# A change to a kernel

A Trainium2 kernel in Tile. Each change is traced through the code before it is run; then its result is given, and at the end why.

## The inputs

From the reference program:

~~~python
D_MODEL = 1024
BATCH = 1
SEQ = 256
DEPTH = 4
N_MIXERS = 3
N_A = (DEPTH + 2) // 3
N_B = (DEPTH + 1) // 3
N_C = DEPTH // 3
CONV_KERNEL = 31
DA_HEADS = 8
DA_HEAD_DIM = 64
Q_BLOCK = 128
GMLP_FFN = 6 * D_MODEL
GMLP_HALF = GMLP_FFN // 2
GMLP_GROUPS = 4
CHUNK = 128
FFN_DIM = ((8 * D_MODEL // 3 + 127) // 128) * 128
FFN_CONV = 3
ALPHA = (2 * DEPTH) ** 0.25
BETA = (8 * DEPTH) ** -0.25
LN_EPS = 1e-5
RMS_EPS = 1e-5
kernel_name = "hybrid_conv_diffattn_gmlp_deepnorm"
_first_inputs = setup_inputs
_narrow_inputs = setup_inputs
~~~

The reference program's inputs, by name, type and shape:

~~~text
x: float32 [1, 256, 1024]
a_w_in: float32 [2, 1024, 2048]
a_b_in: float32 [2, 2048]
a_w_dw: float32 [2, 31, 1024]
a_b_dw: float32 [2, 1024]
a_ln_g: float32 [2, 1024]
a_ln_b: float32 [2, 1024]
a_w_out: float32 [2, 1024, 1024]
a_b_out: float32 [2, 1024]
b_w_qkv: float32 [1, 1024, 3072]
b_lq1: float32 [1, 64]
b_lk1: float32 [1, 64]
b_lq2: float32 [1, 64]
b_lk2: float32 [1, 64]
b_subln_g: float32 [1, 128]
b_w_o: float32 [1, 1024, 1024]
c_w_in: float32 [1, 1024, 6144]
c_b_in: float32 [1, 6144]
c_ln_g: float32 [1, 3072]
c_ln_b: float32 [1, 3072]
c_w_s: float32 [1, 4, 128, 128]
c_b_s: float32 [1, 4, 128]
c_w_out: float32 [1, 3072, 1024]
c_b_out: float32 [1, 1024]
f_w_up: float32 [4, 1024, 5632]
f_b_up: float32 [4, 5632]
f_w_dw: float32 [4, 3, 5632]
f_b_dw: float32 [4, 5632]
f_w_down: float32 [4, 2816, 1024]
f_b_down: float32 [4, 1024]
ln_mix_g: float32 [4, 1024]
ln_mix_b: float32 [4, 1024]
ln_ffn_g: float32 [4, 1024]
ln_ffn_b: float32 [4, 1024]
~~~

## The kernel

This version passes the check below. Lines that stand in the diff are not repeated here, as marked.

~~~python
import math
from contextlib import ExitStack
import concourse.bass as bass
import concourse.tile as tile
from concourse import mybir
from concourse.masks import make_identity
from concourse._compat import with_exitstack
F32 = mybir.dt.float32
F32R = mybir.dt.float32r
BF16 = mybir.dt.bfloat16
AF = mybir.ActivationFunctionType
ALU = mybir.AluOpType
AX = mybir.AxisListType
P = 128
D = 1024
T = 256
KT = D // P
DEPTH = 4
F = 2816
NPAIR = F // 256
KW = 31
PAD = KW - 1
HEADS = 8
# ... lines 24 to 30 stand in the diff
    pe, dve, act, pool = nc.tensor, nc.vector, nc.scalar, nc.gpsimd
    const = ctx.enter_context(tc.tile_pool(name="const", bufs=1))
    wpool = ctx.enter_context(tc.tile_pool(name="wpool", bufs=4))
    vecs = ctx.enter_context(tc.tile_pool(name="vecs", bufs=1))
    small = ctx.enter_context(tc.tile_pool(name="small", bufs=8))
    accp = ctx.enter_context(tc.tile_pool(name="accp", bufs=1, space=bass.MemoryType.PSUM))
    mmp = ctx.enter_context(tc.tile_pool(name="mmp", bufs=4, space=bass.MemoryType.PSUM))
    ident = const.tile([P, P], F32, name="ident")
    make_identity(nc, ident)
    neghalf = const.tile([P, 1], F32, name="neghalf")
    pool.memset(neghalf, -0.5)
    def bank():
        return mmp.tile([P, 512], F32, name="mm", tag="mm")
    def acc_bank(t, h):
# ... lines 45 to 50 stand in the diff
        return raw
# ... lines 52 to 59 stand in the diff
    def unit_cols(w, c0, n=256, k0=0, kn=KT):
        return halves(load(cols(w, c0, n, k0, kn), kn, n), kn, n)
    def unit_rows(w, k0):
        return halves(load(w[k0 * P:(k0 + 2) * P, :].rearrange("(k p) n -> p k n", p=P), 2, D), 2, D)
    def split(dst_h, dst_l, raw):
        act.activation(out=dst_h, in_=raw, func=AF.Identity)
        dve.tensor_tensor(out=dst_l, in0=raw, in1=dst_h.bitcast(F32), op=ALU.subtract)
    def mm3(ps, lh, ll, rh, rl, start, stop):
        pe.matmul(out=ps, lhsT=lh, rhs=rh, start=start, stop=False)
        pe.matmul(out=ps, lhsT=lh, rhs=rl, start=False, stop=False)
        pe.matmul(out=ps, lhsT=ll, rhs=rh, start=False, stop=stop)
    def bcast(vec, n, name, pool_=None, bufs=None):
# ... lines 72 to 84 stand in the diff
    def rstd_of(var, eps, scale=1.0):
        ve = small.tile([P, 1], F32, name="ve")
        dve.tensor_scalar(out=ve, in0=var, scalar1=scale, scalar2=eps, op0=ALU.mult, op1=ALU.add)
        rs = small.tile([P, 1], F32, name="rs")
        pool.tensor_tensor(out=rs, in0=ve, in1=neghalf, op=ALU.pow)
        return rs
    def stats_of(chunks):
        st = small.tile([P, len(chunks), 6], F32, name="bnst", tag=f"bnst{len(chunks)}")
        for c, ap in enumerate(chunks):
            dve.bn_stats(out=st[:, c, :], in_=ap)
        mv = small.tile([P, 2], F32, name="mv")
        dve.bn_aggr(out=mv, in_=st)
        return mv, rstd_of(mv[:, 1:2], EPS)
    xa = [const.tile([P, D], F32, name=f"xa{t}") for t in range(2)]
# ... lines 99 to 127 stand in the diff
            s = slice(h * 512, (h + 1) * 512)
            dve.tensor_tensor(out=x[:, s], in0=acc[t][h], in1=x[:, s], op=ALU.add)
        mv, rs = stats_of([x[:, :512], x[:, 512:]])
# ... lines 131 to 149 stand in the diff
            for h in range(2):
# ... lines 151 to 169 stand in the diff
                hp = p.tile([P, T + 2], F32, name="hp", tag="hp", bufs=4)
                pool.memset(hp[:, 0:2], 0.0)
                act.activation(out=hp[:, 2:], in_=ps[:, :T], func=AF.Identity, bias=b_up[:, c:c + 1])
                act.activation(out=yy, in_=ps[:, :T].rearrange("p (t n) -> p t n", t=2), func=AF.Identity, scale=w2[:, c:c + 1], bias=cb[:, c:c + 1])
                for d, w_ in ((1, w1), (0, w0)):
                    dve.scalar_tensor_tensor(out=yy, in0=hp[:, d:d + T].rearrange("p (t n) -> p t n", t=2), scalar=w_[:, c:c + 1], in1=yy, op0=ALU.mult, op1=ALU.add)
            def up(pr):
                y = [p.tile([P, 2, 2, P], F32, name=f"y{s}", tag=f"y{s}") for s in range(2)]
                if pr == 0:
                    raws = [load(cols(wu, s * F), KT, 256) for s in range(2)]
                    bks = [[bank() for n in range(2)] for s in range(2)]
# ... lines 181 to 298 stand in the diff
                lk = bcast(ins["b_lk" + n][j], 64, "lk" + n, p, 1)
                dve.tensor_tensor(out=lq, in0=lq, in1=lk, op=ALU.mult)
                e = p.tile([P, 1], F32, name="le" + n, tag="le" + n, bufs=1)
                dve.reduce_sum(out=e, in_=lq, axis=AX.X)
                act.activation(out=e, in_=e, func=AF.Exp)
                es.append(e)
            nlam = p.tile([P, 1], F32, name="nlam", tag="nlam", bufs=1)
            dve.tensor_tensor(out=nlam, in0=es[0], in1=es[1], op=ALU.subtract)
            dve.tensor_scalar(out=nlam, in0=nlam, scalar1=lam_init, scalar2=-1.0, op0=ALU.add, op1=ALU.mult)
# ... lines 308 to 323 stand in the diff
            oh = p.tile([P, 2, HEADS, P], F32R, name="oh", tag="oh", bufs=1)
            ol = p.tile([P, 2, HEADS, P], F32R, name="ol", tag="ol", bufs=1)
            cnt = [0]
# ... lines 327 to 355 stand in the diff
                mx = small.tile([P, 2], F32, name="mx")
                dve.reduce_max(out=mx, in_=sv, axis=AX.X)
                dve.tensor_scalar(out=mx, in0=mx, scalar1=-0.125, scalar2=None, op0=ALU.mult)
                sm = small.tile([P, 2], F32, name="sm")
                for c in range(2):
                    act.activation(out=s[:, c, 0:nk], in_=s[:, c, 0:nk], func=AF.Exp, scale=0.125, bias=mx[:, c:c + 1], accum_out=sm[:, c:c + 1])
                rc = small.tile([P, 2], F32, name="rc")
                dve.reciprocal(out=rc, in_=sm)
                dve.tensor_tensor(out=rc[:, 1:2], in0=rc[:, 1:2], in1=nlam, op=ALU.mult)
# ... lines 365 to 377 stand in the diff
                sq = p.tile([P, P], F32, name="sq", tag="sq")
                ss = small.tile([P, 1], F32, name="ss")
# ... lines 380 to 460 stand in the diff
                    for t in range(2):
                        pe.matmul(out=sv[:, (2 * t + n) * P:(2 * t + n + 1) * P], lhsT=v[t][:, c * P:(c + 1) * P], rhs=wsT[:, c // 6, :], start=True, stop=True)
                gi = pr // 3
                sb = p.tile([P, 4, P], F32, name="sb", tag="sb", bufs=1)
                dve.tensor_tensor(out=sb, in0=sv.rearrange("p (m t) -> p m t", t=P), in1=bs[:, gi:gi + 1, :].broadcast_to([P, 4, P]), op=ALU.add)
# ... lines 466 to 508 stand in the diff
        "f_w_up", "f_b_up", "f_w_dw", "f_b_dw", "f_w_down", "f_b_down",
        "ln_mix_g", "ln_mix_b", "ln_ffn_g", "ln_ffn_b"]
def kernel(**inputs):
    import numpy as _np
    import concourse.bacc as _bacc
    from concourse.bass_utils import run_bass_kernel_spmd as _run
    nc = _bacc.Bacc("TRN2", target_bir_lowering=False, num_devices=1)
    arrays, aps = {}, {}
    for name in _INS:
        a = _np.ascontiguousarray(inputs[name])
        arrays[f"in_{name}_dram"] = a
# ... lines 520 to 525 stand in the diff
~~~

## The check

Each version is built for the chip and then run in the instruction-level simulator with its race detector on. The run must end, and the outputs must be finite and agree with the reference within bounds. A version can fail by a data race, a semaphore race, a deadlock, NaN or inf, wrong values, a read of memory that it has not written, or a refusal by the build. The simulator fills memory that was never written with NaN and refuses most reads of bytes that still belong to an earlier tile. Tile gives a tile its slot at its first write; tiles of one tag take their slots in the order in which the code first writes them, while other ready work may be reordered; a deadlock over slots is found when the kernel is built.

## Change 1, to the kernel above

~~~diff
--- before.py
+++ after.py
@@ -24,7 +24,8 @@
 HALF = 3072
 ALPHA = (2 * DEPTH) ** 0.25
 EPS = 1e-5
-PE_TAPS = 8
+PE_TAPS = 10
+PE_TAPS_LAST = (10, 18)
 @with_exitstack
 def trunk(ctx: ExitStack, tc: tile.TileContext, ins, out):
     nc = tc.nc
@@ -45,6 +46,7 @@
         return accp.tile([P, 512], F32, name=f"acc{t}{h}", tag=f"acc{t}{h}")
     def accs():
         return [[acc_bank(t, h) for h in range(2)] for t in range(2)]
+    order = {}
     def load(src, a, b):
         raw = wpool.tile([P, a, b], F32, name="raw", tag="raw")
         nc.sync.dma_start(out=raw, in_=src)
@@ -52,8 +54,11 @@
     def halves(raw, a, b):
         hi = wpool.tile([P, a, b], F32R, name="whi", tag="whi")
         lo = wpool.tile([P, a, b], F32R, name="wlo", tag="wlo")
-        act.activation(out=hi, in_=raw, func=AF.Identity)
-        dve.tensor_tensor(out=lo, in0=raw, in1=hi.bitcast(F32), op=ALU.subtract)
+        with ExitStack() as st:
+            for ins_ in order.values():
+                st.enter_context(tc.issue_after(ins_))
+            act.activation(out=hi, in_=raw, func=AF.Identity)
+            dve.tensor_tensor(out=lo, in0=raw, in1=hi.bitcast(F32), op=ALU.subtract)
         return hi, lo
     def cols(w, c0, n=256, k0=0, kn=KT):
         return w[k0 * P:(k0 + kn) * P, c0:c0 + n].rearrange("(k p) n -> p k n", p=P)
@@ -72,13 +77,17 @@
         t = (pool_ or vecs).tile([P, n], F32, name=name, tag=name, bufs=bufs)
         nc.sync.dma_start(out=t, in_=vec.rearrange("(o n) -> o n", o=1).broadcast_to([P, n]))
         return t
-    def rows_to_cols(dst, srcs):
+    def load_rows(srcs):
+        tiles = []
+        for src in srcs:
+            t = vecs.tile([P, P], F32, name="prow", tag="prow", bufs=6)
+            nc.sync.dma_start(out=t[:src.shape[0], :], in_=src)
+            tiles.append((t, src.shape[0]))
+        return tiles
+    def to_cols(dst, tiles, ps=None):
         n0 = 0
-        ps = bank()
-        for src in srcs:
-            r = src.shape[0]
-            t = vecs.tile([P, P], F32, name="prow", tag="prow", bufs=2)
-            nc.sync.dma_start(out=t[:r, :], in_=src)
+        ps = ps or bank()
+        for t, r in tiles:
             pe.transpose(out=ps[:, n0:n0 + r], in_=t[:r, :], identity=ident[:r, :r])
             n0 += r
         dve.tensor_copy(dst[:, :n0], ps[:, :n0])
@@ -99,29 +108,25 @@
     xT = const.tile([P, 2, KT, P], F32, name="xT")
     xT_h = const.tile([P, 2, KT, P], F32R, name="xT_h")
     xT_l = const.tile([P, 2, KT, P], F32R, name="xT_l")
-    def to_channels(t, raw):
-        pss = []
+    def to_channels(t, lv):
         for q in range(2):
-            ps = bank()
+            ps = bank() if t == 0 else acc_bank(0, q)
             psv = ps.rearrange("p (k n) -> p k n", k=4)
             for k in range(4):
                 pe.transpose(out=psv[:, k, :], in_=xa[t][:, (4 * q + k) * P:(4 * q + k + 1) * P], identity=ident)
             sl = (slice(None), t, slice(4 * q, 4 * q + 4))
-            if raw:
-                if q:
-                    act.activation(out=xT[sl], in_=psv, func=AF.Identity)
-                else:
-                    dve.tensor_copy(xT[sl], psv)
-            pss.append((xT[sl] if raw else psv, xT_h[sl], xT_l[sl]))
-        return pss
-    def split_channels(pss):
-        for src, h, l in pss:
-            split(h, l, src)
-    def residual(t, nb):
-        if nb is None:
+            if q:
+                order["act"] = act.activation(out=xT[sl], in_=psv, func=AF.Identity).ins
+            else:
+                order["dve"] = dve.tensor_copy(xT[sl], psv).ins
+        if lv["halves"]:
+            for q in range(2):
+                sl = (slice(None), t, slice(4 * q, 4 * q + 4))
+                split(xT_h[sl], xT_l[sl], xT[sl])
+        if lv["nb"] is None:
             dve.tensor_scalar(out=xa[t], in0=xa[t], scalar1=ALPHA, scalar2=None, op0=ALU.mult)
         else:
-            dve.scalar_tensor_tensor(out=xa[t], in0=xa[t], scalar=ALPHA, in1=nb, op0=ALU.mult, op1=ALU.add)
+            dve.scalar_tensor_tensor(out=xa[t], in0=xa[t], scalar=ALPHA, in1=lv["nb"], op0=ALU.mult, op1=ALU.add)
     def layer_norm(t, acc, lv):
         x = xa[t]
         for h in range(2):
@@ -131,19 +136,38 @@
         for h in range(2):
             s = slice(h * 512, (h + 1) * 512)
             dve.scalar_tensor_tensor(out=x[:, s], in0=x[:, s], scalar=mv[:, 0:1], in1=lv["g"][:, s], op0=ALU.subtract, op1=ALU.mult)
-            dve.scalar_tensor_tensor(out=x[:, s], in0=x[:, s], scalar=rs, in1=lv["b"][:, s], op0=ALU.mult, op1=ALU.add)
+        for h in range(2):
+            s = slice(h * 512, (h + 1) * 512)
+            order["dve"] = dve.scalar_tensor_tensor(out=x[:, s], in0=x[:, s], scalar=rs, in1=lv["b"][:, s], op0=ALU.mult, op1=ALU.add).ins
             if lv["last"]:
                 nc.sync.dma_start(out=out[0, t * P:(t + 1) * P, s], in_=x[:, s])
-        if not lv["last"]:
-            pss = to_channels(t, lv["raw"])
-            split_channels(pss)
-            residual(t, lv["nb"])
-    def col_mm(ps, wt_, n, t, x, k, start, stop):
-        pe.matmul(out=ps[:, t * P:(t + 1) * P], lhsT=wt_[:, k, n * P:(n + 1) * P], rhs=x[:, t, k, :], start=start, stop=stop)
-    def proj_cols(ps, wh, wl, n):
+    def finish(acc, lv, steps):
+        for s in steps[0]:
+            s()
+        layer_norm(0, acc, lv)
+        for n, s in enumerate(steps[1]):
+            if n == 3 and not lv["last"]:
+                to_channels(0, lv)
+            s()
+        if len(steps[1]) < 4 and not lv["last"]:
+            to_channels(0, lv)
+        layer_norm(1, acc, lv)
+        return lambda: to_channels(1, lv)
+    def proj_cols(ps, ws, n):
+        wh, wl = ws
         for k in range(KT):
             mm3(ps[:, :T], wh[:, k, n * P:(n + 1) * P], wl[:, k, n * P:(n + 1) * P],
                 xT_h[:, :, k, :], xT_l[:, :, k, :], k == 0, k == KT - 1)
+    def proj_cols_f32(ps, w, n, t):
+        for k in range(KT):
+            pe.matmul(out=ps[:, t * P:(t + 1) * P], lhsT=w[:, k, n * P:(n + 1) * P], rhs=xT[:, t, k, :], start=k == 0, stop=k == KT - 1)
+    def proj_tokens(ps, ws, t):
+        for k in range(KT):
+            wh, wl = ws[k // 4]
+            mm3(ps, xT_h[:, t, k, :], xT_l[:, t, k, :], wh[:, k % 4, :], wl[:, k % 4, :], k == 0, k == KT - 1)
+    def proj_tokens_f32(ps, ws, t):
+        for k in range(KT):
+            pe.matmul(out=ps, lhsT=xT[:, t, k, :], rhs=ws[k // 4][:, k % 4, :], start=k == 0, stop=k == KT - 1)
     def proj_rows(acc, t, hh, hl, ws, kl, k0, nk):
         wh, wl = ws
         for k in range(2):
@@ -151,19 +175,21 @@
                 hs = slice(h * 512, (h + 1) * 512)
                 mm3(acc[t][h], hh[:, t, kl + k, :], hl[:, t, kl + k, :], wh[:, k, hs], wl[:, k, hs], k0 + k == 0, k0 + k == nk - 1)
     def ffn_params(i):
-        prm = vecs.tile([P, 264], F32, name="prm", tag="prm", bufs=2)
         bu = ins["f_b_up"][i].rearrange("(r c) -> r c", c=P)
         bd = ins["f_b_dw"][i].rearrange("(r c) -> r c", c=P)
         wd = ins["f_w_dw"][i].rearrange("k (r c) -> k r c", c=P)
-        rows_to_cols(prm, [bu, bd, wd[0], wd[1], wd[2]])
-        cb = prm[:, 220:264]
-        dve.tensor_tensor(out=cb, in0=prm[:, 176:220], in1=prm[:, 0:44], op=ALU.mult)
-        dve.tensor_tensor(out=cb, in0=cb, in1=prm[:, 44:88], op=ALU.add)
-        return [prm[:, 44 * k:44 * (k + 1)] for k in range(6)]
-    def ffn(i, prm, lv):
+        rows = load_rows([bu, bd, wd[0], wd[1], wd[2]])
+        def turned():
+            prm = vecs.tile([P, 264], F32, name="prm", tag="prm", bufs=2)
+            to_cols(prm, rows)
+            cb = prm[:, 220:264]
+            dve.tensor_tensor(out=cb, in0=prm[:, 176:220], in1=prm[:, 0:44], op=ALU.mult)
+            dve.tensor_tensor(out=cb, in0=cb, in1=prm[:, 44:88], op=ALU.add)
+            return [prm[:, 44 * k:44 * (k + 1)] for k in range(6)]
+        return turned
+    def ffn(i, prm, lv, turn, nxt):
         with tc.tile_pool(name=f"ffn{i}", bufs=2) as p:
             b_up, _, w0, w1, w2, cb = prm
-            acc = accs()
             wu, wdn = ins["f_w_up"][i], ins["f_w_down"][i]
             pend = []
             def taps(ps, c, yy):
@@ -181,118 +207,182 @@
                     for t in range(2):
                         for s in range(2):
                             for n in range(2):
-                                for k in range(KT):
-                                    col_mm(bks[s][n], raws[s], n, t, xT, k, k == 0, k == KT - 1)
+                                proj_cols_f32(bks[s][n], raws[s], n, t)
+                        if t == 0:
+                            turn()
                     for s in range(2):
                         for n in range(2):
                             taps(bks[s][n], s * 22 + n, y[s][:, :, n, :])
                 else:
                     for s in range(2):
-                        hi, lo = unit_cols(wu, s * F + pr * 256)
+                        ws = unit_cols(wu, s * F + pr * 256)
                         for n in range(2):
                             ps = bank()
-                            proj_cols(ps, hi, lo, n)
+                            proj_cols(ps, ws, n)
                             taps(ps, s * 22 + pr * 2 + n, y[s][:, :, n, :])
                 act.activation(out=y[0], in_=y[0], func=AF.Silu)
                 dve.tensor_tensor(out=y[0], in0=y[0], in1=y[1], op=ALU.mult)
-                hh = p.tile([P, 2, 2, P], F32R, name="hh", tag="hh", bufs=4)
-                hl = p.tile([P, 2, 2, P], F32R, name="hl", tag="hl", bufs=4)
+                hh = p.tile([P, 2, 2, P], F32R, name="hh", tag="hh", bufs=5)
+                hl = p.tile([P, 2, 2, P], F32R, name="hl", tag="hl", bufs=5)
                 split(hh, hl, y[0])
                 pend.append((pr, hh, hl))
-            def down(items):
-                ws = [unit_rows(wdn, 2 * pr) for pr, _, _ in items]
-                for t in range(2):
-                    for (pr, hh, hl), w in zip(items, ws):
-                        proj_rows(acc, t, hh, hl, w, 0, 2 * pr, 22)
-                    if items[-1][0] == NPAIR - 1:
-                        layer_norm(t, acc, lv)
+            def down(pr, hh, hl, w, t):
+                proj_rows(acc, t, hh, hl, w, 0, 2 * pr, 22)
             for pr in range(NPAIR):
                 up(pr)
-                if pr >= 2 and pr < NPAIR - 1:
-                    down([pend.pop(0)])
-            down(pend)
-    def proj_out(hh, hl, w, lv):
-        acc = accs()
-        ws = [unit_rows(w, 2 * q) for q in range(4)]
-        for t in range(2):
-            for q in range(4):
-                proj_rows(acc, t, hh, hl, ws[q], 2 * q, 2 * q, KT)
-            layer_norm(t, acc, lv)
+                if pr == 0:
+                    acc = accs()
+                if pr == 3 and nxt:
+                    nxt = nxt()
+                if pr == 6 and nxt:
+                    nxt = nxt()
+                if pr >= 3 and pr < NPAIR - 1:
+                    it = pend.pop(0)
+                    w = unit_rows(wdn, 2 * it[0])
+                    for t in range(2):
+                        down(*it, w, t)
+            its = [(*it, unit_rows(wdn, 2 * it[0])) for it in pend]
+            return finish(acc, lv, [[lambda it=it, t=t: down(*it, t) for it in its] for t in range(2)]), nxt
     def conv_params(j):
-        prm = vecs.tile([P, 40 + KW * 8], F32, name="cprm", tag="cprm", bufs=1)
         rws = [ins["a_b_in"][j].rearrange("(r c) -> r c", c=P)] + \
               [ins[n][j].rearrange("(r c) -> r c", c=P) for n in ("a_b_dw", "a_ln_g", "a_ln_b")]
         wrow = ins["a_w_dw"][j].rearrange("k (r c) -> (k r) c", c=P)
-        rows_to_cols(prm, rws + [wrow[0:124], wrow[124:248]])
-        return prm
-    def conv(j, prm, lv):
+        rows = load_rows(rws + [wrow[0:124], wrow[124:248]])
+        def turned(ps=None):
+            prm = vecs.tile([P, 40 + KW * 8], F32, name="cprm", tag="cprm")
+            to_cols(prm, rows, ps)
+            return prm
+        return turned
+    def conv_weights(j, pr):
+        return [load(cols(ins["a_w_in"][j], s * D + pr * 256), KT, 256) for s in (1, 0)]
+    def conv(j, prm, lv, turn, nxt, w_first):
         with tc.tile_pool(name=f"conv{j}", bufs=2) as p:
-            b_in, b_dw, lg, lb, wt = prm[:, 0:16], prm[:, 16:24], prm[:, 24:32], prm[:, 32:40], prm[:, 40:]
             hp = p.tile([P, KT, PAD + T], F32, name="chp", tag="chp", bufs=1)
             pool.memset(hp[:, :, 0:PAD], 0.0)
             cv = p.tile([P, KT, T], F32, name="cv", tag="cv", bufs=1)
-            win = ins["a_w_in"][j]
-            def tap(c, k):
-                return hp[:, c, k:k + T], wt[:, k * 8 + c:k * 8 + c + 1]
-            for pr in range(4):
-                wa, wg = load(cols(win, pr * 256), KT, 256), load(cols(win, D + pr * 256), KT, 256)
-                bks = [[bank() for s in range(2)] for n in range(2)]
+            wout = ins["a_w_out"][j]
+            def project(pr, ws=None):
+                ws = ws or conv_weights(j, pr)
+                bks = [[acc_bank(n, s) if pr == 1 else bank() for s in range(2)] for n in range(2)]
                 for t in range(2):
-                    for n in range(2):
-                        for s, w_ in ((1, wg), (0, wa)):
-                            for k in range(KT):
-                                col_mm(bks[n][s], w_, n, t, xT, k, k == 0, k == KT - 1)
+                    for n, s in ((0, 0), (1, 0), (0, 1), (1, 1)) if pr == 0 and t == 0 else ((0, 0), (0, 1), (1, 0), (1, 1)):
+                        proj_cols_f32(bks[n][s], ws[s], n, t)
+                    if pr == 0 and t == 0:
+                        turn()
+                return bks
+            b0 = project(0, w_first)
+            if callable(prm):
+                prm = prm(acc_bank(1, 1))
+            b_in, b_dw, lg, lb, wt = prm[:, 0:16], prm[:, 16:24], prm[:, 24:32], prm[:, 32:40], prm[:, 40:]
+            def glu(pr, bks):
                 for n in range(2):
                     c = 2 * pr + n
                     sg = p.tile([P, T], F32, name="sg", tag="sg")
-                    act.activation(out=sg, in_=bks[n][1][:, :T], func=AF.Sigmoid, bias=b_in[:, 8 + c:9 + c])
-                    dve.scalar_tensor_tensor(out=hp[:, c, PAD:], in0=bks[n][0][:, :T], scalar=b_in[:, c:c + 1], in1=sg, op0=ALU.add, op1=ALU.mult)
-                for k in range(PE_TAPS, KW):
+                    act.activation(out=sg, in_=bks[n][0][:, :T], func=AF.Sigmoid, bias=b_in[:, 8 + c:9 + c])
+                    dve.scalar_tensor_tensor(out=hp[:, c, PAD:], in0=bks[n][1][:, :T], scalar=b_in[:, c:c + 1], in1=sg, op0=ALU.add, op1=ALU.mult)
+            def w_tap(c, k):
+                return wt[:, k * 8 + c:k * 8 + c + 1]
+            def dve_taps(pr, k0, k1, t0=0, t1=T, first=PE_TAPS):
+                for k in range(k0, k1):
                     for c in (2 * pr, 2 * pr + 1):
-                        y = cv[:, c, :]
-                        x_, w_ = tap(c, k)
-                        if k == PE_TAPS:
-                            dve.tensor_scalar(out=y, in0=x_, scalar1=w_, scalar2=b_dw[:, c:c + 1], op0=ALU.mult, op1=ALU.add)
+                        y, x_ = cv[:, c, t0:t1], hp[:, c, k + t0:k + t1]
+                        if k == first:
+                            dve.tensor_scalar(out=y, in0=x_, scalar1=w_tap(c, k), scalar2=b_dw[:, c:c + 1], op0=ALU.mult, op1=ALU.add)
                         else:
-                            dve.scalar_tensor_tensor(out=y, in0=x_, scalar=w_, in1=y, op0=ALU.mult, op1=ALU.add)
-            tm = [[acc_bank(t, h) for h in range(2)] for t in range(2)]
+                            dve.scalar_tensor_tensor(out=y, in0=x_, scalar=w_tap(c, k), in1=y, op0=ALU.mult, op1=ALU.add)
             def region(c, t):
                 return tm[t][c // 4][:, (c % 4) * P:(c % 4 + 1) * P]
-            for c in range(KT):
-                for k in range(PE_TAPS):
-                    dg = p.tile([P, P], F32, name="dg", tag="dg", bufs=16)
-                    act.activation(out=dg, in_=ident, func=AF.Identity, scale=wt[:, k * 8 + c:k * 8 + c + 1])
-                    for t in range(2):
-                        pe.matmul(out=region(c, t), lhsT=hp[:, c, k + t * P:k + (t + 1) * P], rhs=dg, start=c % 4 == 0 and k == 0, stop=False)
-            for c in range(KT):
+            def pe_taps(pr, k0, k1, ts=(0, 1)):
+                for k in range(k0, k1):
+                    for c in (2 * pr, 2 * pr + 1):
+                        dg = p.tile([P, P], F32, name="dg", tag="dg", bufs=12)
+                        act.activation(out=dg, in_=ident, func=AF.Identity, scale=w_tap(c, k))
+                        for t in ts:
+                            pe.matmul(out=region(c, t), lhsT=hp[:, c, k + t * P:k + (t + 1) * P], rhs=dg, start=c % 4 == 0 and k == 0, stop=False)
+            def add_rest(pr, t):
+                for c in (2 * pr, 2 * pr + 1):
+                    pe.matmul(out=region(c, t), lhsT=cv[:, c, t * P:(t + 1) * P], rhs=ident, start=False, stop=c % 4 == 3)
+            n0, n1 = PE_TAPS_LAST
+            KM = (PE_TAPS + KW) // 2
+            glu(0, b0)
+            dve_taps(0, PE_TAPS, KM)
+            b1 = project(1)
+            glu(1, b1)
+            dve_taps(0, KM, KW)
+            tm = accs()
+            dve_taps(1, PE_TAPS, KM)
+            b2 = project(2)
+            nxt = nxt()
+            glu(2, b2)
+            dve_taps(1, KM, KW)
+            pe_taps(0, 0, PE_TAPS)
+            pe_taps(1, 0, PE_TAPS)
+            b3 = project(3)
+            dve_taps(2, PE_TAPS, KM)
+            glu(3, b3)
+            nxt = nxt()
+            ws = [unit_rows(wout, 0)]
+            dve_taps(2, KM, KW)
+            pe_taps(2, 0, PE_TAPS)
+            pe_taps(3, 0, n0)
+            ws.append(unit_rows(wout, 2))
+            for pr in range(3):
                 for t in range(2):
-                    pe.matmul(out=region(c, t), lhsT=cv[:, c, t * P:(t + 1) * P], rhs=ident, start=False, stop=c % 4 == 3)
+                    add_rest(pr, t)
+            dve_taps(3, n0, KW, 0, P, n0)
+            add_rest(3, 0)
             z = [p.tile([P, D], F32, name=f"z{t}", tag=f"z{t}", bufs=1) for t in range(2)]
-            sw = p.tile([P, 2, KT, P], F32, name="sw", tag="sw", bufs=1)
             hh = p.tile([P, 2, KT, P], F32R, name="chh", tag="chh", bufs=1)
             hl = p.tile([P, 2, KT, P], F32R, name="chl", tag="chl", bufs=1)
             def normalise(t):
                 mv, rs = stats_of([tm[t][0], tm[t][1]])
                 for h in range(2):
-                    dve.tensor_scalar(out=z[t][:, h * 512:(h + 1) * 512], in0=tm[t][h], scalar1=mv[:, 0:1], scalar2=rs, op0=ALU.subtract, op1=ALU.mult)
+                    order["dve"] = dve.tensor_scalar(out=z[t][:, h * 512:(h + 1) * 512], in0=tm[t][h], scalar1=mv[:, 0:1], scalar2=rs, op0=ALU.subtract, op1=ALU.mult).ins
+            def activate(t):
                 for q in range(2):
                     ps = bank()
                     for n in range(4):
                         pe.transpose(out=ps[:, n * P:(n + 1) * P], in_=z[t][:, (4 * q + n) * P:(4 * q + n + 1) * P], identity=ident)
+                    sw = p.tile([P, 4, P], F32, name="sw", tag="sw")
                     for n in range(4):
                         c = 4 * q + n
-                        act.activation(out=sw[:, t, c, :], in_=ps[:, n * P:(n + 1) * P], func=AF.Silu, scale=lg[:, c:c + 1], bias=lb[:, c:c + 1])
+                        act.activation(out=sw[:, n, :], in_=ps[:, n * P:(n + 1) * P], func=AF.Silu, scale=lg[:, c:c + 1], bias=lb[:, c:c + 1])
                     sl = (slice(None), t, slice(4 * q, 4 * q + 4))
-                    split(hh[sl], hl[sl], sw[sl])
-            for t in range(2):
-                normalise(t)
-            proj_out(hh, hl, ins["a_w_out"][j], lv)
-    def attention(li, j, lv):
+                    split(hh[sl], hl[sl], sw)
+            normalise(0)
+            pe_taps(3, n0, n1, (1,))
+            dve_taps(3, n1, KW, P, T, n1)
+            activate(0)
+            add_rest(3, 1)
+            normalise(1)
+            ws += [unit_rows(wout, 4), unit_rows(wout, 6)]
+            acc = accs()
+            def step(t, q):
+                proj_rows(acc, t, hh, hl, ws[q], 2 * q, 2 * q, KT)
+                if t == 0 and q == 1:
+                    activate(1)
+            return finish(acc, lv, [[lambda t=t, q=q: step(t, q) for q in range(4)] for t in range(2)]), nxt
+    def attention_params(li, j):
+        rows = load_rows([ins["b_subln_g"][j:j + 1, :]])
+        lam_init = 0.8 - 0.6 * math.exp(-0.3 * li)
+        def turned():
+            sub = vecs.tile([P, 8], F32, name="sub")
+            to_cols(sub, rows)
+            dve.tensor_scalar(out=sub[:, 1:2], in0=sub[:, 0:1], scalar1=1.0 - lam_init, scalar2=None, op0=ALU.mult)
+            return sub
+        return turned
+    def attention(li, j, sub, lv, turn, nxt):
         lam_init = 0.8 - 0.6 * math.exp(-0.3 * li)
         with tc.tile_pool(name=f"attn{j}", bufs=2) as p:
-            sub = p.tile([P, 8], F32, name="sub", tag="sub", bufs=1)
-            rows_to_cols(sub, [ins["b_subln_g"][j:j + 1, :]])
-            dve.tensor_scalar(out=sub[:, 1:2], in0=sub[:, 0:1], scalar1=1.0 - lam_init, scalar2=None, op0=ALU.mult)
+            w = ins["b_w_qkv"][j]
+            v = p.tile([P, 2, D], F32, name="v", tag="v", bufs=1)
+            raws = [load(cols(w, 2 * D, 512, 4 * kk, 4), 4, 512) for kk in range(2)]
+            for t in range(2):
+                ps = bank()
+                proj_tokens_f32(ps, raws, t)
+                if t == 0:
+                    turn()
+                act.activation(out=v[:, t, 0:512], in_=ps, func=AF.Identity)
             es = []
             for n in ("1", "2"):
                 lq = bcast(ins["b_lq" + n][j], 64, "lq" + n, p, 1)
@@ -308,16 +398,11 @@
             mask = p.tile([P, 2 * P], F32, name="mask", tag="mask", bufs=1)
             pool.memset(mask, 0.0)
             pool.affine_select(out=mask[:, P:], in_=mask[:, P:], pattern=[[-1, P]], compare_op=ALU.is_ge, fill=-1e30, base=0, channel_multiplier=1)
-            w = ins["b_w_qkv"][j]
-            v = p.tile([P, 2, D], F32, name="v", tag="v", bufs=1)
-            ws = [[unit_cols(w, 2 * D + c * 512, 512, 4 * kk, 4) for kk in range(2)] for c in range(2)]
+            ws = [unit_cols(w, 2 * D + 512, 512, 4 * kk, 4) for kk in range(2)]
             for t in range(2):
-                for c in range(2):
-                    vp = bank()
-                    for kt in range(KT):
-                        wh, wl = ws[c][kt // 4]
-                        mm3(vp, xT_h[:, t, kt, :], xT_l[:, t, kt, :], wh[:, kt % 4, :], wl[:, kt % 4, :], kt == 0, kt == KT - 1)
-                    act.activation(out=v[:, t, c * 512:(c + 1) * 512], in_=vp, func=AF.Identity)
+                ps = bank()
+                proj_tokens(ps, ws, t)
+                act.activation(out=v[:, t, 512:], in_=ps, func=AF.Identity)
             qz = [p.tile([P, 2, T], F32, name=f"qz{n}", tag=f"qz{n}", bufs=1) for n in range(4)]
             for q in qz:
                 pool.memset(q, 0.0)
@@ -327,29 +412,29 @@
             def abank():
                 cnt[0] += 1
                 return acc_bank(cnt[0] % 4 // 2, cnt[0] % 2)
-            def project(hp_):
+            def projections(hp_):
                 wq = unit_cols(w, hp_ * 256)
                 wk = unit_cols(w, D + hp_ * 256)
-                res = []
-                for n in range(2):
+                res = [[None, None], [None, None]]
+                def q_step(n):
                     ps = bank()
-                    proj_cols(ps, *wq, n)
-                    q_ = qz[(2 * hp_ + n) % 4]
+                    proj_cols(ps, wq, n)
+                    q_ = res[n][0] = qz[(2 * hp_ + n) % 4]
                     for c in range(2):
                         act.activation(out=q_[c * 64:(c + 1) * 64, c, :], in_=ps[c * 64:(c + 1) * 64, :T], func=AF.Identity)
+                def k_step(n):
                     ps = bank()
-                    proj_cols(ps, *wk, n)
-                    k_ = p.tile([P, T], F32, name="kT", tag="kT", bufs=4)
+                    proj_cols(ps, wk, n)
+                    k_ = res[n][1] = p.tile([P, T], F32, name="kT", tag="kT", bufs=4)
                     act.activation(out=k_, in_=ps[:, :T], func=AF.Identity)
-                    res.append((q_, k_))
-                return res
+                return res, [lambda: q_step(0), lambda: k_step(0), lambda: q_step(1), lambda: k_step(1)]
             def weights(qT, kT, t):
                 nk = (t + 1) * P
                 ps = abank()
                 psv = ps.rearrange("p (c n) -> p c n", c=2)[:, :, 0:nk]
                 for c in range(2):
                     pe.matmul(out=psv[:, c, :], lhsT=qT[:, c, t * P:(t + 1) * P], rhs=kT[:, 0:nk], start=True, stop=True)
-                s = p.tile([P, 2, T], F32, name="s", tag="s", bufs=3)
+                s = p.tile([P, 2, T], F32, name="s", tag="s", bufs=4)
                 sv = s[:, :, 0:nk]
                 mk = mask[:, 2 * P - nk:].unsqueeze(1).broadcast_to([P, 2, nk])
                 dve.tensor_tensor(out=sv, in0=psv, in1=mk, op=ALU.add)
@@ -365,13 +450,15 @@
                 dve.tensor_scalar(out=s[:, 0, 0:nk], in0=s[:, 0, 0:nk], scalar1=rc[:, 0:1], scalar2=None, op0=ALU.mult)
                 dve.scalar_tensor_tensor(out=s[:, 0, 0:nk], in0=s[:, 1, 0:nk], scalar=rc[:, 1:2], in1=s[:, 0, 0:nk], op0=ALU.mult, op1=ALU.add)
                 return s
-            def values(h, s, t, on):
+            def turn_weights(s, t):
                 nk = (t + 1) * P
                 pa = abank()
                 for kb in range(t + 1):
                     pe.transpose(out=pa[:, kb * P:(kb + 1) * P], in_=s[:, 0, kb * P:(kb + 1) * P], identity=ident)
-                aT = p.tile([P, T], F32, name="aT", tag="aT")
+                aT = p.tile([P, T], F32, name="aT", tag="aT", bufs=4)
                 dve.tensor_copy(aT[:, 0:nk], pa[:, 0:nk])
+                return aT
+            def values(h, aT, t, on):
                 po = abank()
                 for kb in range(t + 1):
                     pe.matmul(out=po[:, 0:P], lhsT=aT[:, kb * P:(kb + 1) * P], rhs=v[:, kb, h * P:(h + 1) * P], start=kb == 0, stop=kb == t)
@@ -380,81 +467,115 @@
                 act.activation(out=sq, in_=po[:, 0:P], func=AF.Square, accum_out=ss)
                 rs = rstd_of(ss, EPS, 1.0 / P)
                 act.activation(out=on[:, t, :], in_=po[:, 0:P], func=AF.Identity, scale=rs)
-            def heads(hp_, qk):
+            def turn_head(h, on):
+                ps = abank()
+                for t in range(2):
+                    pe.transpose(out=ps[:, t * P:(t + 1) * P], in_=on[:, t, :], identity=ident)
+                pst = ps[:, :T].rearrange("p (t n) -> p t n", t=2)
+                act.activation(out=oh[:, :, h, :], in_=pst, func=AF.Identity, scale=sub[:, 1:2])
+                dve.scalar_tensor_tensor(out=ol[:, :, h, :], in0=pst, scalar=sub[:, 1:2], in1=oh[:, :, h, :].bitcast(F32), op0=ALU.mult, op1=ALU.subtract)
+            def run(pair, pieces, before):
+                hp_, qk = pair
                 sw = [[weights(qk[n][0], qk[n][1], t) for t in range(2)] for n in range(2)]
+                pieces[0]()
+                before()
+                pieces[1]()
+                aT = [[turn_weights(sw[n][t], t) for t in range(2)] for n in range(2)]
+                pieces[2]()
+                on = [p.tile([P, 2, P], F32, name="on", tag="on", bufs=3) for n in range(2)]
                 for n in range(2):
-                    h = 2 * hp_ + n
-                    on = p.tile([P, 2, P], F32, name="on", tag="on")
                     for t in range(2):
-                        values(h, sw[n][t], t, on)
-                    ps = abank()
-                    for t in range(2):
-                        pe.transpose(out=ps[:, t * P:(t + 1) * P], in_=on[:, t, :], identity=ident)
-                    pst = ps[:, :T].rearrange("p (t n) -> p t n", t=2)
-                    act.activation(out=oh[:, :, h, :], in_=pst, func=AF.Identity, scale=sub[:, 1:2])
-                    dve.scalar_tensor_tensor(out=ol[:, :, h, :], in0=pst, scalar=sub[:, 1:2], in1=oh[:, :, h, :].bitcast(F32), op0=ALU.mult, op1=ALU.subtract)
-            qk = project(0)
-            for hp_ in range(4):
-                nxt = project(hp_ + 1) if hp_ < 3 else None
-                heads(hp_, qk)
-                qk = nxt
-            proj_out(oh, ol, ins["b_w_o"][j], lv)
-    def gmlp(j, lv):
-        with tc.tile_pool(name=f"gmlp{j}", bufs=2) as p:
-            bu = p.tile([P, 24], F32, name="gbu", tag="gbu", bufs=1)
-            rows_to_cols(bu, [ins["c_b_in"][j][0:HALF].rearrange("(r c) -> r c", c=P)])
-            wsT = p.tile([P, 4, P], F32, name="wsT", tag="wsT", bufs=1)
-            rows_to_cols(wsT.rearrange("p g t -> p (g t)"), [ins["c_w_s"][j, gi] for gi in range(4)])
+                        values(2 * hp_ + n, aT[n][t], t, on[n])
+                pieces[3]()
+                def end():
+                    for n in range(2):
+                        turn_head(2 * hp_ + n, on[n])
+                return end
+            qk, st = projections(0)
+            for s in st:
+                s()
+            prm = nxt()
+            end = lambda: None
+            for hp_ in range(3):
+                nqk, st = projections(hp_ + 1)
+                end = run((hp_, qk), st, end)
+                qk = nqk
+            prm = prm()
+            wo = [unit_rows(ins["b_w_o"][j], 2 * q) for q in range(4)]
+            abank = bank
+            acc = accs()
+            def step(t, q):
+                proj_rows(acc, t, oh, ol, wo[q], 2 * q, 2 * q, KT)
+            end = run((3, qk), [lambda: step(0, 0), lambda: step(0, 1), lambda: step(0, 2), lambda: None], end)
+            return finish(acc, lv, [[lambda: step(1, 0), end, lambda: step(0, 3)], [lambda q=q: step(1, q) for q in (1, 2, 3)]]), prm
+    def gmlp_params(j):
+        rows_b = load_rows([ins["c_b_in"][j][0:HALF].rearrange("(r c) -> r c", c=P)])
+        rows_w = load_rows([ins["c_w_s"][j, gi] for gi in range(4)])
+        bs = vecs.tile([P, 4, P], F32, name="bs")
+        nc.sync.dma_start(out=bs, in_=ins["c_b_s"][j].rearrange("(o g) t -> o g t", o=1).broadcast_to([P, 4, P]))
+        def turned():
+            bu = vecs.tile([P, 24], F32, name="gbu")
+            to_cols(bu, rows_b)
+            wsT = vecs.tile([P, 4, P], F32, name="wsT")
+            to_cols(wsT.rearrange("p g t -> p (g t)"), rows_w)
             for gi in range(4):
                 pool.affine_select(out=wsT[:, gi, :], in_=wsT[:, gi, :], pattern=[[1, P]], compare_op=ALU.is_ge, fill=0.0, base=0, channel_multiplier=-1)
-            bs = p.tile([P, 4, P], F32, name="bs", tag="bs", bufs=1)
-            nc.sync.dma_start(out=bs, in_=ins["c_b_s"][j].rearrange("(o g) t -> o g t", o=1).broadcast_to([P, 4, P]))
+            return bu, wsT, bs
+        return turned
+    def gmlp(j, prm, lv, turn, nxt):
+        bu, wsT, bs = prm
+        with tc.tile_pool(name=f"gmlp{j}", bufs=2) as p:
             w = ins["c_w_in"][j]
             v = [p.tile([P, HALF], F32, name=f"gv{t}", tag=f"gv{t}", bufs=1) for t in range(2)]
             st = [p.tile([P, 6, 6], F32, name=f"gst{t}", tag=f"gst{t}", bufs=1) for t in range(2)]
-            def v_chunks(cl):
-                ws, bv = {}, {}
-                for c in cl:
-                    bv[c] = bcast(ins["c_b_in"][j][HALF + c * 512:HALF + (c + 1) * 512], 512, "gbv", p, 2)
-                    ws[c] = [unit_cols(w, HALF + c * 512, 512, 4 * kk, 4) for kk in range(2)]
+            def v_chunk(c):
+                cs = slice(c * 512, (c + 1) * 512)
+                src = [cols(w, HALF + c * 512, 512, 4 * kk, 4) for kk in range(2)]
+                ws = [load(s, 4, 512) if c == 0 else halves(load(s, 4, 512), 4, 512) for s in src]
+                bv = bcast(ins["c_b_in"][j][HALF + c * 512:HALF + (c + 1) * 512], 512, "gvec", p, 3)
                 for t in range(2):
-                    for c in cl:
-                        cs = slice(c * 512, (c + 1) * 512)
-                        vp = bank()
-                        for kt in range(KT):
-                            wh, wl = ws[c][kt // 4]
-                            mm3(vp, xT_h[:, t, kt, :], xT_l[:, t, kt, :], wh[:, kt % 4, :], wl[:, kt % 4, :], kt == 0, kt == KT - 1)
-                        dve.tensor_tensor(out=v[t][:, cs], in0=vp, in1=bv[c], op=ALU.add)
-                        act.activation(out=v[t][:, cs], in_=v[t][:, cs], func=AF.Gelu)
-                        dve.bn_stats(out=st[t][:, c, :], in_=v[t][:, cs])
-            v_chunks([0, 1])
-            for c in range(2, 6):
-                v_chunks([c])
+                    vp = bank()
+                    if c == 0:
+                        proj_tokens_f32(vp, ws, t)
+                        if t == 0:
+                            turn()
+                    else:
+                        proj_tokens(vp, ws, t)
+                    dve.tensor_tensor(out=v[t][:, cs], in0=vp, in1=bv, op=ALU.add)
+                    act.activation(out=v[t][:, cs], in_=v[t][:, cs], func=AF.Gelu)
+                    dve.bn_stats(out=st[t][:, c, :], in_=v[t][:, cs])
+            v_chunk(0)
+            for c in range(1, 6):
+                v_chunk(c)
+            pend = []
+            us = {}
+            def project(pr):
+                ws = unit_cols(w, pr * 256)
+                u = us[pr] = p.tile([P, 2, 2, P], F32, name="u", tag="u", bufs=3)
+                for n in range(2):
+                    c = 2 * pr + n
+                    ps = bank()
+                    proj_cols(ps, ws, n)
+                    act.activation(out=u[:, :, n, :], in_=ps[:, :T].rearrange("p (t n) -> p t n", t=2), func=AF.Gelu, bias=bu[:, c:c + 1])
+            project(0)
             mvs = []
             for t in range(2):
                 mv = small.tile([P, 2], F32, name="mv")
                 dve.bn_aggr(out=mv, in_=st[t])
                 mvs.append((mv, rstd_of(mv[:, 1:2], EPS)))
-            for c in range(6):
+            def normalise(c):
                 cs = slice(c * 512, (c + 1) * 512)
-                gv = bcast(ins["c_ln_g"][j][cs], 512, "glg", p, 1)
-                bv = bcast(ins["c_ln_b"][j][cs], 512, "glb", p, 1)
+                gv = bcast(ins["c_ln_g"][j][cs], 512, "gvec", p, 3)
+                bv = bcast(ins["c_ln_b"][j][cs], 512, "gvec", p, 3)
                 for t in range(2):
                     mv, rs = mvs[t]
                     dve.scalar_tensor_tensor(out=v[t][:, cs], in0=v[t][:, cs], scalar=mv[:, 0:1], in1=gv, op0=ALU.subtract, op1=ALU.mult)
                     dve.scalar_tensor_tensor(out=v[t][:, cs], in0=v[t][:, cs], scalar=rs, in1=bv, op0=ALU.mult, op1=ALU.add)
             acc = accs()
-            pend = []
             def gate(pr):
-                hi, lo = unit_cols(w, pr * 256)
-                u = p.tile([P, 2, 2, P], F32, name="u", tag="u", bufs=3)
+                u = us.pop(pr)
                 hh = p.tile([P, 2, 2, P], F32R, name="ghh", tag="ghh", bufs=4)
                 hl = p.tile([P, 2, 2, P], F32R, name="ghl", tag="ghl", bufs=4)
-                for n in range(2):
-                    c = 2 * pr + n
-                    ps = bank()
-                    proj_cols(ps, hi, lo, n)
-                    act.activation(out=u[:, :, n, :], in_=ps[:, :T].rearrange("p (t n) -> p t n", t=2), func=AF.Gelu, bias=bu[:, c:c + 1])
                 sv = bank()
                 for n in range(2):
                     c = 2 * pr + n
@@ -466,43 +587,52 @@
                 dve.tensor_tensor(out=u, in0=sb.rearrange("p (t n) q -> p t n q", t=2), in1=u, op=ALU.mult)
                 split(hh, hl, u)
                 pend.append((pr, hh, hl))
-            def down(items):
-                ws = [unit_rows(ins["c_w_out"][j], 2 * pr) for pr, _, _ in items]
-                for t in range(2):
-                    for (pr, hh, hl), w_ in zip(items, ws):
-                        proj_rows(acc, t, hh, hl, w_, 0, 2 * pr, 24)
-                    if items[-1][0] == 11:
-                        layer_norm(t, acc, lv)
+            def down(pr, hh, hl, w_, t):
+                proj_rows(acc, t, hh, hl, w_, 0, 2 * pr, 24)
+            normalise(0)
             for pr in range(12):
+                if pr in (4, 8):
+                    nxt = nxt()
+                if pr < 11:
+                    project(pr + 1)
+                if pr % 2 == 0 and pr < 10:
+                    normalise(pr // 2 + 1)
                 gate(pr)
                 if pr >= 2 and pr < 11:
-                    down([pend.pop(0)])
-            down(pend)
+                    it = pend.pop(0)
+                    w_ = unit_rows(ins["c_w_out"][j], 2 * it[0])
+                    for t in range(2):
+                        down(*it, w_, t)
+            its = [(*it, unit_rows(ins["c_w_out"][j], 2 * it[0])) for it in pend]
+            return finish(acc, lv, [[lambda it=it, t=t: down(*it, t) for it in its] for t in range(2)]), nxt
     mix_bias = [ins["a_b_out"][0], None, ins["c_b_out"][0], ins["a_b_out"][1]]
-    def ln_vectors(kind, i, nbias, raw, last=False):
+    def ln_vectors(kind, i, nbias, halves_, last=False):
         return {"g": bcast(ins[f"ln_{kind}_g"][i], D, "lng"), "b": bcast(ins[f"ln_{kind}_b"][i], D, "lnb"),
-                "nb": None if nbias is None else bcast(nbias, D, "nb"), "raw": raw, "last": last}
-    for t in range(2):
+                "nb": None if nbias is None else bcast(nbias, D, "nb"), "halves": halves_, "last": last}
+    def load_x(t):
         nc.sync.dma_start(out=xa[t], in_=ins["x"][0, t * P:(t + 1) * P, :])
-    nb = bcast(mix_bias[0], D, "nb")
-    for t in range(2):
-        to_channels(t, True)
-        residual(t, nb)
-    cprm = conv_params(0)
+    load_x(0)
+    first = {"halves": False}
+    w_first = conv_weights(0, 0)
+    load_x(1)
+    prm = conv_params(0)
+    first["nb"] = bcast(mix_bias[0], D, "nb")
+    to_channels(0, first)
+    def turn():
+        to_channels(1, first)
     for i in range(DEPTH):
         lv = ln_vectors("mix", i, ins["f_b_down"][i], True)
-        prm = ffn_params(i)
+        nxt = lambda i=i: ffn_params(i)
         if i % 3 == 0:
-            conv(i // 3, cprm, lv)
+            turn, prm = conv(i // 3, prm, lv, turn, nxt, w_first if i == 0 else None)
         elif i % 3 == 1:
-            attention(i, i // 3, lv)
+            turn, prm = attention(i, i // 3, prm, lv, turn, nxt)
         else:
-            gmlp(i // 3, lv)
+            turn, prm = gmlp(i // 3, prm, lv, turn, nxt)
         last = i == DEPTH - 1
-        lv = ln_vectors("ffn", i, None if last else mix_bias[i + 1], (i + 1) % 3 == 0, last)
-        if (i + 1) % 3 == 0 and not last:
-            cprm = conv_params((i + 1) // 3)
-        ffn(i, prm, lv)
+        lv = ln_vectors("ffn", i, None if last else mix_bias[i + 1], (i + 1) % 3 != 0, last)
+        nxt = [lambda: conv_params((i + 1) // 3), lambda: attention_params(i + 1, (i + 1) // 3), lambda: gmlp_params((i + 1) // 3)][(i + 1) % 3]
+        turn, prm = ffn(i, prm, lv, turn, None if last else nxt)
 _INS = ["x", "a_w_in", "a_b_in", "a_w_dw", "a_b_dw", "a_ln_g", "a_ln_b", "a_w_out", "a_b_out",
         "b_w_qkv", "b_lq1", "b_lk1", "b_lq2", "b_lk2", "b_subln_g", "b_w_o",
         "c_w_in", "c_b_in", "c_ln_g", "c_ln_b", "c_w_s", "c_b_s", "c_w_out", "c_b_out",
@@ -520,6 +650,7 @@
         aps[name] = nc.dram_tensor(f"in_{name}_dram", a.shape, mybir.dt.from_np(a.dtype), kind="ExternalInput").ap()
     out = nc.dram_tensor("out_0_dram", (1, T, D), F32, kind="ExternalOutput").ap()
     with tile.TileContext(nc) as tc:
-        trunk(tc, aps, out)
+        with tc.manual_schedule(engines={mybir.EngineType.PE}):
+            trunk(tc, aps, out)
     r = _run(nc, [arrays], core_ids=[0])
     return r.results[0]["out_0_dram"]
~~~

### Trace

1. The diff, hunk by hunk.
 - Constants: PE_TAPS is 10, PE_TAPS_LAST is (10, 18).
 - `halves` runs inside `tc.issue_after` for the entries of `order`.
 - `rows_to_cols` splits into `load_rows` (tag prow, bufs 6) and `to_cols` (optional PSUM tile).
 - `to_channels` uses mm banks for t=0 and acc00/acc01 for t=1, and includes the residual.
 - `finish` returns a deferred `to_channels(1, lv)`.
 - New `proj_*` helpers. ffn pipelines deeper (hh/hl bufs 5) and calls `turn` and `nxt`.
 - conv is re-pipelined over mm and acc banks, with dg bufs 12.
 - attention is split into pieces, with s, aT and on rings of 4, 4 and 3.
 - gmlp projects ahead, with gvec bufs 3.
 - The driver defers turns and parameters. PE is scheduled manually.

2. SBUF space, in bytes per partition, with 32-byte padding.
 - wpool: 3 tags x 4 x 8192 = 98304.
 - const: 512 + 32 + 8192 x 4 = 33312.
 - vecs: lng, lnb, nb 12288; prow 3072; prm 2112; cprm 1152; sub 32; gbu 96; wsT 2048; bs 2048. Sum 22848.
 - small: 8 x (7 x 32 + 64) = 2304.
 - Base 156768.
 - conv: 9152 + 8192 + 2048 (sg) + 6144 (dg) + 8192 (z) + 16384 (chh, chl) + 4096 (sw) = 54208, total 210976.
 - attention: v 8192, lambda vectors 1024 + 96, mask 1024, qz 8192, oh/ol 16384, kT 4096, s 8192, aT 4096, sq 1024, on 3072. Sum 55392, total 212160.
 - gmlp: 24576 + 320 + 6144 + 6144 + 16384 + 2048 = 55616, total 212384.
 - ffn is smaller: 4224 + 8192 + 20480.
 The Trainium skill's SBUF page gives about 208 KiB usable, 212992. The tightest pool leaves a few hundred bytes. It fits, narrowly.

3. PSUM: four mm slots and four acc tags make eight 2 KiB banks, the whole memory.

4. conv startup on PE, in code order. `project(0)` takes all four mm banks, and its t=0 matmuls read only xT[:, 0]. `turn()` then transposes xa[1] into acc00/acc01, not into mm, so it does not wait on b0. Next, `prm = prm(acc_bank(1, 1))` turns 16+8+8+8+124+124 = 288 columns into acc11. Could this wait on glu, which needs prm? It cannot, because it takes no mm bank. The tile has 512 columns and cprm has 40+248 = 288.

5. Bank reuse in conv. `project(1)` uses acc00 to acc11 after the turn and parameter copies. `glu(0, b0)` frees mm, `glu(1, b1)` frees acc, and `tm = accs()` is created after b1. `project(2)` needs b0 freed; `project(3)` needs b2 freed, and `glu(2, b2)` stands before it. The second `nxt = nxt()` takes an mm bank after `glu(3, b3)`. Each wait is met by work earlier in the code.

6. Operand pairing: `conv_weights` loads s in (1, 0), so ws[0] is the gate half at offset D. `glu` applies Sigmoid to bks[n][0] with bias column 8+c and multiplies by bks[n][1] with bias column c. Correct.

7. Tap coverage. Pairs 0 to 2: PE 0..9; DVE 10..19 and 20..30 (KM = 20), with first=10 initialising cv. Pair 3, t=0: PE 0..9, DVE 10..30 with first=n0=10. Pair 3, t=1: PE 0..9 and 10..17, DVE 18..30 with first=18 over columns 128..255. All 31 taps and one bias occur in each half. The largest hp index is 30+256 = 286, the tile's width.

8. Accumulation bits. `start=c % 4 == 0 and k == 0` fires at c=0 and c=4 for each t. Regions c=1..3 come later with clear bits and overwrite, as the Trainium skill's PSUM page states. The start at c=4 falls in `pe_taps(2, ...)`, before anything else in tm[t][1]. `add_rest(3, t)` writes c=7 last with stop. `normalise(0)` reads tm[0], while the later `pe_taps(3, n0, n1, (1,))` writes tm[1] only.

9. In `project` and ffn pair 0, t=1 starts a new group in a bank where t=0 is finished. A start clears bits, not data, so the completed half survives.

10. Deferred turn. `lambda: to_channels(1, lv)` reads the old lv["nb"] after the driver has created the next nb, tag "nb", bufs 1. Does the new DMA overwrite it, or block? The new tile gets its slot at its first write, once the old tile's accessors are done, including the residual traced later. The old residual needs weights, transposes and xa[1], but not the new nb. The new nb is first read in the next `to_channels(0, lv)`. Weight DMAs on sync are ready work that may pass the waiting DMA, since only PE is held to code order. There is no cycle and no overwrite. lng and lnb are read inside `finish`, before their successors exist.

11. Acc tag order: ffn creates `acc = accs()` after `up(0)`, hence after the turn's acc00/acc01. gmlp creates it after `v_chunk(0)`, and attention's abank rotation also follows its turn. The turn's t=1 write of xT and xT_h precedes every t=1 projection. The halves flags are True for ffn, attention and gmlp inputs; conv needs only xT.

12. Row tiles: ffn loads 5, conv 6, gmlp 1+4, attention 1, against 6 slots. Each set is turned before the next loads (pr 3 then 6 in ffn, 4 then 8 in gmlp). In ffn the lambdas read `i` during the same iteration, so late binding is harmless.

13. ffn pipeline: at pr=3 pend holds four and pops 0; at pr=9 it pops 6; after pr=10 four remain (7..10). hh needs at most 4 of 5 slots, and four unit_rows fill whi exactly. Rows reach k=21 = nk-1, so stop is correct. `steps[1]` has four entries, so `to_channels(0, lv)` runs before the last. gmlp leaves three, 9..11, in four slots, and takes the `< 4` branch.

14. attention. `run` issues weights for a pair (4 s tiles), four turns (aT 4), then values, with the pieces of the next projections spread between and after them. `on` uses 3 slots: the previous pair's two are turned by `before()`, ahead of new values. qz alternates: pair 1 writes qz2/3 while pair 0 reads qz0/1. The kT ring holds two pairs.

15. Last pair. `abank = bank` rebinds the closure variable, so scratch moves to mm before `accs()` is written. Step(0,1) reads heads 2,3, turned in run 2. Step(0,2) comes after `before()`, which turns heads 4,5. Heads 6,7 are turned by `end` before step(0,3). acc[1] starts with step(1,0) and finishes with q=3.

16. gmlp: u has 3 slots with at most pr and pr+1 live. gvec tiles are consumed in creation order. mv and rs held through the loop are not displaced, and nothing else in it allocates those tags.

17. `issue_after` adds edges only towards earlier instructions of the same engine, so code order satisfies them all. An order entry's own inputs never depend on the weight split that follows it. Whether `.ins` and `manual_schedule` behave as named is builder behaviour that the printed lines do not settle.

18. Weighing. No missing tap, stale read or slot cycle was found. The riskiest new access is the late read of old nb beside a one-slot successor, closed by slot assignment at first write and by the new nb's first reader coming later. The remaining doubts are the narrow SBUF margin and the manual PE order. The forecast is that the version passes.

Verdict before the run: it passes the check (chance of passing: 83 in 100).

### Result

The version passed the check.

## Why change 1 passed

A near version deadlocked:

~~~text
DeadlockException: Deadlock detected!
Tile mm_214 (needed by I-215, InstMatmult from kernel.py::91) is waiting for a slot of tag 'mm' (without tag= or offset=, a tile's tag is its name) of pool 'mmp' (bufs=4); all of that tag's slots are held by mm_132, mm_133, mm_134, mm_135.
Tile prow_444 (needed by I-445, InstDMACopy from kernel.py::84) is waiting for a slot of tag 'prow' (without tag= or offset=, a tile's tag is its name) of pool 'vecs' (bufs=6); all of that tag's slots are held by prow_101, prow_103, prow_93, prow_95, prow_97, prow_99.
[cut]
~~~

From that version to this one:

~~~diff
--- before.py
+++ after.py
@@ -85,7 +85,7 @@
             tiles.append((t, src.shape[0]))
         return tiles
-    def to_cols(dst, tiles):
+    def to_cols(dst, tiles, ps=None):
         n0 = 0
-        ps = bank()
+        ps = ps or bank()
         for t, r in tiles:
             pe.transpose(out=ps[:, n0:n0 + r], in_=t[:r, :], identity=ident[:r, :r])
@@ -249,7 +249,7 @@
         wrow = ins["a_w_dw"][j].rearrange("k (r c) -> (k r) c", c=P)
         rows = load_rows(rws + [wrow[0:124], wrow[124:248]])
-        def turned():
+        def turned(ps=None):
             prm = vecs.tile([P, 40 + KW * 8], F32, name="cprm", tag="cprm")
-            to_cols(prm, rows)
+            to_cols(prm, rows, ps)
             return prm
         return turned
@@ -273,5 +273,5 @@
             b0 = project(0, w_first)
             if callable(prm):
-                prm = prm()
+                prm = prm(acc_bank(1, 1))
             b_in, b_dw, lg, lb, wt = prm[:, 0:16], prm[:, 16:24], prm[:, 24:32], prm[:, 32:40], prm[:, 40:]
             def glu(pr, bks):
~~~

The easiest place to break is the start of the first conv. `b0 = project(0, w_first)` holds all four slots of tag `mm` (bufs=4). They are released only by `glu(0, b0)`, which reads `b_in` out of `prm`. `prm` is made by `to_cols`, which transposes six row tiles into a PSUM tile.

In this version `prm = prm(acc_bank(1, 1))` and `ps = ps or bank()` put those transposes in tag `acc11`. That tag is free there, because `turn()` uses only `acc_bank(0, q)`, and `project(1)` takes `acc11` later. The copy into `cprm` therefore needs no `mm` slot, `glu(0, b0)` can run, and the four banks come free.

The near version called `prm()` with `ps = bank()`, a fifth `mm` tile. Its message shows `mm_214` waiting with all slots held by `mm_132` to `mm_135`, which are likely the four tiles of `b0`. `prow_444` waits behind six held `prow` tiles, the number that `conv_params` loads; they are held because their transposes never run. The rule comes from the message and the slot behaviour stated with the check: a tile waits for a slot of its tag, and here the release depended on the waiter.

On a chip. No chip run of this version is shown, and a pass in the simulator leaves that open.

The trace in hindsight. The forecast was right. Step 4 decided it: parameters go to `acc11`, "It cannot, because it takes no mm bank", with 288 columns in 512, which recounts correctly.

Step 14's "the previous pair's two are turned by `before()`, ahead of new values" is true; by that order two slots of `on` would do, so three suffice. Step 16's "nothing else in it allocates those tags" is also true: `nxt = nxt()` at pr 4 and 8 stands in the loop, but allocates no `mv` or `rs`.

Step 17 left builder behaviour open; the pass settles that `.ins`, `issue_after` and `manual_schedule` build here, and that the pools of step 2 fit.

To carry over. When a change defers a parameter turn until after a projection that holds every slot of a PSUM tag, check that the turn's scratch tile uses another tag, because the read that frees those slots may need the turned parameters.
